# A change to a kernel

A Trainium2 kernel in raw Bass. Each change is traced through the code before it is run; then its result is given, and at the end why.

## The inputs

From the reference program:

~~~python
D_MODEL = 1024
BATCH = 1
SEQ = 256
DEPTH = 2
CTX_LEN = 256
GRID_W = 64
N_HEADS = 8
HEAD_DIM = 64
ATT_W = N_HEADS * HEAD_DIM
WIN_ROWS = 8
WIN_COLS = 16
HY_W = 512
HY_ORDER = 2
HY_SHORT = 3
HY_EMB = 33
HY_BANDS = (HY_EMB - 1) // 2
HY_FILT = 64
HY_DECAY_TARGET = 1e-2
HY_FAST_PCT = 0.3
HY_SLOW_PCT = 1.5
HY_MAX_DECAY = math.log(HY_DECAY_TARGET) / HY_FAST_PCT
HY_MIN_DECAY = math.log(HY_DECAY_TARGET) / HY_SLOW_PCT
HY_DECAY_SHIFT = 0.05
PROJ_W = 3 * ATT_W + 3 * HY_W + 2 * D_MODEL
D_FF = 2816
N_EXPERTS = 8
TOP_K = 2
N_DENSE = (DEPTH + 1) // 2
N_MOE = DEPTH // 2
N_MOD = 6
EPS = 1e-6
kernel_name = "hybrid_na_hyena_moe_dit_block"
_drawn_inputs = setup_inputs
def setup_inputs(seed: int = 0) -> dict:
    key = jax.random.key(seed)
    ks = jax.random.split(key, 32)
    f32 = jnp.float32
    def nrm(k, shape, s):
        return s * jax.random.normal(k, shape, f32)
    D = D_MODEL
    return {
        'x': nrm(ks[0], (BATCH, SEQ, D), 1.0),
        'c': nrm(ks[1], (BATCH, D), 1.0),
        'ctx': nrm(ks[2], (BATCH, CTX_LEN, D), 1.0),
        'c_ctx': nrm(ks[3], (D,), 1.0),
        'w_mod': nrm(ks[4], (DEPTH, D, N_MOD * D), 0.5 * D ** -0.5),
        'b_mod': nrm(ks[5], (DEPTH, N_MOD * D), 0.02),
        'norm1_g': 1.0 + nrm(ks[6], (DEPTH, D), 0.02),
        'norm2_g': 1.0 + nrm(ks[7], (DEPTH, D), 0.02),
        'w_in': nrm(ks[8], (DEPTH, D, PROJ_W), D ** -0.5),
        'rpb': nrm(ks[9], (DEPTH, N_HEADS, 2 * WIN_ROWS - 1, 2 * WIN_COLS - 1), 0.1),
        'hy_conv_w': nrm(ks[10], (DEPTH, HY_SHORT, 3 * HY_W), HY_SHORT ** -0.5),
        'hy_conv_b': nrm(ks[11], (DEPTH, 3 * HY_W), 0.02),
        'hy_w1': nrm(ks[12], (DEPTH, HY_EMB, HY_FILT), HY_EMB ** -0.5),
        'hy_b1': nrm(ks[13], (DEPTH, HY_FILT), 0.1),
        'hy_w2': nrm(ks[14], (DEPTH, HY_FILT, HY_FILT), HY_FILT ** -0.5),
        'hy_b2': nrm(ks[15], (DEPTH, HY_FILT), 0.1),
        'hy_w3': nrm(ks[16], (DEPTH, HY_FILT, HY_ORDER * HY_W), 0.05 * HY_FILT ** -0.5),
        'hy_freq': 1.0 + nrm(ks[17], (DEPTH, 2, HY_FILT), 0.02),
        'hy_bias': nrm(ks[18], (DEPTH, HY_ORDER, HY_W), 0.5),
        'w_pa': nrm(ks[19], (DEPTH, ATT_W, D), ATT_W ** -0.5),
        'w_pb': nrm(ks[20], (DEPTH, HY_W, D), HY_W ** -0.5),
        'w_o': nrm(ks[21], (DEPTH, D, D), D ** -0.5),
        'ffn_w1': nrm(ks[22], (N_DENSE, D, D_FF), D ** -0.5),
        'ffn_w3': nrm(ks[23], (N_DENSE, D, D_FF), D ** -0.5),
        'ffn_w2': nrm(ks[24], (N_DENSE, D_FF, D), D_FF ** -0.5),
        'moe_router': nrm(ks[25], (N_MOE, D, N_EXPERTS), D ** -0.5),
        'moe_w1': nrm(ks[26], (N_MOE, N_EXPERTS, D, D_FF), D ** -0.5),
        'moe_w3': nrm(ks[27], (N_MOE, N_EXPERTS, D, D_FF), D ** -0.5),
        'moe_w2': nrm(ks[28], (N_MOE, N_EXPERTS, D_FF, D), D_FF ** -0.5),
        'final_g': 1.0 + nrm(ks[29], (D,), 0.02),
    }
def setup_inputs(seed=0):
    import zlib
    import numpy as np
    out = dict(_drawn_inputs(seed))
    spreads = {}
    factors = {'norm1_g': 6.966,
     'norm2_g': 15.917,
     'rpb': 48.185,
     'hy_conv_b': 8.0,
     'hy_b1': 3.435,
     'hy_b2': 2.899,
     'hy_freq': 8.0,
     'final_g': 8.87}
    for name, (base, spread) in spreads.items():
        noise = np.random.default_rng([zlib.crc32(name.encode()), seed]).standard_normal(out[name].shape)
        drawn = base * np.exp(spread * noise) if base else spread * noise
        out[name] = __import__('jax').numpy.asarray(drawn.astype(out[name].dtype))
    for name, factor in factors.items():
        out[name] = (out[name] * factor).astype(out[name].dtype)
    return out
~~~

## The kernel

This version passes the check below. Parts that the changes do not touch are left out, as marked.

~~~python
import math
from contextlib import ExitStack
import numpy as np
import concourse.bass as bass
from concourse import mybir
F32 = mybir.dt.float32
R32 = mybir.dt.float32r
U32 = mybir.dt.uint32
ALU = mybir.AluOpType
ACT = mybir.ActivationFunctionType
AX = mybir.AxisListType.X
P = 128
D = 1024
DK = D // P
L = 256
TOK = 2 * L
PROJ = 5120
ATT_W, HY_W = 512, 512
OFF_U, OFF_GA, OFF_GB = 1536, 3072, 4096
HEADS, HD = 8, 64
GRID, WIN = 64, 16
# ... lines 22 to 25 left out
BLK = 256
NB = FF // BLK
NFFT = 384
BINS = 96
EPS = 1e-6
SCALE = HD ** -0.5
NEG = -1e30
# ... lines 33 to 42 stand in the diff
NU = len(ORDER)
POS = {u: j for j, u in enumerate(ORDER)}
def slot_before(j, slots):
    return j - slots if j >= slots else max(q for q in range(NU) if q % slots == j % slots) - NU
# ... lines 47 to 53 stand in the diff
            base[l][name] = n
            n += count
    return base, n
def build(nc, t, out):
    base, n_units = unit_bases()
    top = ExitStack()
    with top:
        def sem(name):
            return top.enter_context(nc.semaphore(name))
        def sb(stack, name, shape, dt=F32):
            return stack.enter_context(nc.sbuf_tensor(name, shape, dt))
        X = sb(top, "x_residual", [P, DK, TOK])
        ident = sb(top, "ident", [P, P])
        flip = sb(top, "flip", [P, P])
        ones = sb(top, "ones", [P, P])
# ... lines 69 to 85 stand in the diff
        sq = sb(top, "squares", [P, 2, TOK])
        router = sb(top, "router", [P, DK, NE])
        RTH = sb(top, "router_hi", [P, DK, NE], R32)
        RTL = sb(top, "router_lo", [P, DK, NE], R32)
        PS = top.enter_context(nc.psum_tensor("psum", [P, 8, 512], F32))
        st = ExitStack()
# ... lines 92 to 104 stand in the diff
        hy = ExitStack()
        spec = sb(hy, "filter_spectra", [BINS, 2, 5, HY_W])
# ... lines 107 to 112 stand in the diff
        fw1 = sb(fl, "filter_w1", [33, 64])
        fw2 = sb(fl, "filter_w2", [64, 64])
# ... lines 115 to 121 stand in the diff
        Y = sb(cv, "product_spectrum", [BINS, 4, HY_W])
        pt = sb(cv, "product_terms", [BINS, 2, HY_W])
        zt = sb(cv, "conv_sum", [P, 4, L])
        cv.close()
# ... lines 126 to 131 left out
        bias = sb(at, "att_bias", [P, HEADS, 6 * GRID])
        mask = sb(at, "att_mask", [P, 6 * GRID])
        S = sb(at, "scores", [P, 2, TOK])
# ... lines 135 to 154 left out
        EH = sb(mo, "expert_hi", [P, SPLIT, 2048], R32)
# ... lines 156 to 166 left out
        GL = sb(mo, "gathered_lo", [P, DK, P], R32)
# ... lines 168 to 172 left out
        TL = sb(mo, "midT_lo", [P, 2, P], R32)
# ... lines 174 to 185 left out
        tri = sb(mo, "before", [P, P])
        iot = sb(mo, "iota", [P, L])
        mo.close()
        consts_in = sem("consts_in")
        x_in = sem("x_in")
        filt_in = sem("filt_in")
        bias_in = sem("bias_in")
        raw_in = [sem("raw_in0"), sem("raw_in1")]
        hi_done = sem("hi_done")
        lo_done = sem("lo_done")
# ... lines 196 to 207 stand in the diff
        y_t, y_vt, y_d, y_y, y_i, y_z = (sem("y_" + s) for s in ("t", "vt", "d", "y", "i", "z"))
        y_hi, y_lo = sem("y_hi"), sem("y_lo")
        a_s, a_sc, a_ex, a_t, a_pt, a_o = (sem("a_" + s) for s in ("s", "sc", "ex", "t", "pt", "o"))
        a_on, a_ot, a_hi, a_lo = (sem("a_" + s) for s in ("on", "ot", "hi", "lo"))
        a_flip, a_bias = sem("a_flip"), sem("a_bias")
        m_sig, m_sum, m_hi, m_lo = (sem("m_" + s) for s in ("sig", "sum", "hi", "lo"))
        up_silu, up_mid, up_hi, up_lo = (sem("up_" + s) for s in ("silu", "mid", "hi", "lo"))
# ... lines 215 to 226 left out
        evb, n = [{}, {}], 0
# ... lines 228 to 234 left out
        items_before = [0, 16, 32, 48, 56]
        block = top.enter_context(nc.Block())
        @block.sync
        def _(sp):
            def load(u, s, dst, src):
                sp.dma_start(dst, src).then_inc(raw_in[s], 16)
            def free(u):
                if not isinstance(u, int) or u >= 2:
                    sp.wait_ge(lo_done, u - 1)
            def std(w, col):
# ... lines 245 to 260 stand in the diff
                with sp.Fori(0, QKV_U // 2) as i:
                    for s in range(2):
                        free(b["qkv"] + 2 * i + s)
                        load(0, s, raw_std(s), std(t["w_in"][l], (2 * i + s) * BLK))
# ... lines 265 to 275 left out
                if l == 0:
                    with sp.Fori(0, NB) as i:
                        for s, w in enumerate(("ffn_w1", "ffn_w3")):
                            free(b["up"] + 2 * i + s)
# ... lines 280 to 285 stand in the diff
                                 .rearrange("(k p) c -> p k c", p=P))
            sp.wait_ge(lo_done, n_units)
            sp.wait_ge(unit_done, n_units)
            def experts(g):
                with sp.Fori(0, NE) as e:
                    E0 = g * NE + e
                    for j, (kind, b) in enumerate(ORDER):
                        sp.wait_ge(e_lo, NU + NU * E0 + slot_before(j, RAW) + 1)
                        dst = eraw[:, j % RAW, :]
                        if kind < 2:
                            w = t["moe_w1"] if kind == 0 else t["moe_w3"]
                            src = w[bass.ds(e * D, D), b * BLK:(b + 1) * BLK].rearrange("(k p) c -> p k c", p=P)
                            dst = dst.rearrange("p (k c) -> p k c", k=DK)
                        else:
                            src = t["moe_w2"][bass.ds(e * FF + b * BLK, BLK), :].rearrange("(k p) c -> p k c", p=P)
                            dst = dst.rearrange("p (k c) -> p k c", k=2)
                        sp.dma_start(dst, src).then_inc(e_in[j % RAW], 16)
            experts(0)
            sp.wait_ge(flag_ready, 1)
            with sp.If(sp.value_load(overi[0:1, 0:1], min_val=0, max_val=1) == 1):
                experts(1)
            sp.wait_ge(o_ready, DK)
            sp.dma_start(out.rearrange("(k p) t -> p k t", p=P), X[:, :, L:TOK]).then_inc(out_done, 16)
            sp.wait_ge(out_done, 16)
        @block.gpsimd
        def _(pool):
            def load(dst, src, s):
                pool.dma_start(dst, src).then_inc(s, 16)
            small = [(cvec[:], t["cc"]), (ident[:], t["ident"]), (flip[:], t["flip"]), (bmod[:], t["b_mod"]),
                     (g1[:], t["norm1_g"]), (g2[:], t["norm2_g"]), (gf[:], t["final_g"]),
                     (cw[:], t["hy_conv_w"]), (cb[:], t["hy_conv_b"]), (hyb[:], t["hy_bias"]),
                     (router[:], t["moe_router"])]
# ... lines 318 to 335 stand in the diff
                rp = t["rpb"]
                for h in range(HEADS):
                    for half in range(2):
# ... lines 339 to 341 left out
            pool.wait_ge(unit_done, n_units)
# ... lines 343 to 345 left out
        def _(act):
            A = nc.scalar.activation
            def hi(u, s, half):
                act.wait_ge(raw_in[s], 16 * half + 16)
                if not isinstance(u, int) or u >= 2:
                    act.wait_ge(unit_done, u - 1)
                A(WH[:, s, :], raw[:, s, :], ACT.Copy).then_inc(hi_done, 1)
# ... lines 353 to 356 left out
            def ahead_loop(b, i, stride, n):
                u0 = b + n + 2
                hi(u0 + stride * i, n % 2, u0 // 2 + (stride // 2) * i)
            def norm_roots(q):
                c0 = norm_c0[q]
                if q == 0:
                    act.wait_ge(x_in, 32)
                elif q < 4:
                    act.wait_ge(evac, (None, evb[0]["wo"] + WO_U, evb[0]["down"] + DK, evb[1]["wo"] + WO_U)[q])
                for k in range(DK):
                    if 8 * q + k >= 2:
                        act.wait_ge(n_pe, 8 * q + k - 1)
                    if q and k < 2:
                        act.wait_ge(n_lo, items_before[q])
                    A(sq[:, k % 2, c0:TOK], X[:, k, c0:TOK], ACT.Square).then_inc(n_sq, 1)
# ... lines 372 to 377 stand in the diff
                    for s in streams:
# ... lines 379 to 424 stand in the diff
                        ahead_loop(b["u"], i, 2, n)
                        act.wait_ge(unit_done, b["u"] + 2 * i + n + 1)
                        for j in range(2):
# ... lines 428 to 433 stand in the diff
                        act.wait_ge(y_t, n + 1)
                        if n:
# ... lines 436 to 439 left out
                        if o == 1:
                            act.wait_ge(y_z, n + 1)
                            A(OHH[:, :, s * L:(s + 1) * L], zt[:, :, :], ACT.Copy).then_inc(y_hi, 1)
# ... lines 443 to 446 left out
                def probs_out(n, width):
# ... lines 448 to 450 left out
                    A(PT[:, n % 2, 0:width], PS[:, 2 + n % 2, 0:width], ACT.Copy).then_inc(a_pt, 1)
# ... lines 452 to 466 left out
                mb = 4 * l
                if l == 0:
                    act.nop().then_inc(m_sig, 1)
                with act.Fori(0, 2) as i:
                    for n in range(6):
# ... lines 472 to 474 left out
                        if kind < 2:
                            act.wait_ge(m_lo, mb + 2 * i + pair + 1)
                            dst = sga if kind == 0 else sgb
# ... lines 478 to 564 left out
        def _(dve):
            V_ = nc.vector
            TT, TS, STT = V_.tensor_tensor, V_.tensor_scalar, V_.scalar_tensor_tensor
            chain = Chain(dve, dve_chain)
            link = chain.link
# ... lines 570 to 576 stand in the diff
                link(V_.reciprocal(rs[:, c0:TOK], rs[:, c0:TOK]))
                todo = [(k, s) for k in range(DK) for s in streams]
                first = items_before[q]
                def low(j):
                    k, s = todo[j]
# ... lines 582 to 588 stand in the diff
                    if j >= 2:
                        dve.wait_ge(n_lo, it - 1)
                    STT(sq[:, it % 2, 0:L], X[:, k, s * L:(s + 1) * L], scale[:, k, s:s + 1],
# ... lines 592 to 609 stand in the diff
            for l in range(2):
# ... lines 611 to 653 stand in the diff
                    for n in range(2):
                        lo(b["u"] + 2 * i + n + 2, n)
                        for j in range(2):
# ... lines 657 to 659 left out
                            row = U[:, bass.ds(m, 1), :].rearrange("p m (s t) -> p (m s) t", s=2)
# ... lines 661 to 665 left out
                        last.then_inc(evac, 1)
                    chain.exit()
                dve.wait_ge(evac, evb[l]["qkv"])
                for o in range(2):
                    for s in range(l, 2):
# ... lines 671 to 688 left out
                        cols = slice(s * L, (s + 1) * L)
# ... lines 690 to 693 left out
                        dst = zt[:, :, :] if o else U[:, 0:4, cols]
# ... lines 695 to 746 left out
                with dve.Fori(0, 2) as i:
                    chain.enter(i, 2, 2)
                    for n in range(6):
                        pair, kind = n // 3, n % 3
                        lo(b["merge"] + 6 * i + n + 2, n % 2)
                        if kind == 2:
                            q = 4 * l + 2 * i + pair
                            dve.wait_ge(unit_done, b["merge"] + 6 * i + n + 1)
# ... lines 755 to 757 left out
                            TT(sga[:, :, c0:TOK], sga[:, :, c0:TOK], sgb[:, :, c0:TOK], ALU.add).then_inc(m_sum, 1)
                            dve.wait_ge(m_hi, q + 1)
                            mm = bass.ds(2 * (2 * i + pair), 2)
                            TT(ML[:, mm, c0:TOK], sga[:, :, c0:TOK], MH[:, mm, c0:TOK].bitcast(F32), ALU.subtract).then_inc(m_lo, 1)
                    chain.exit()
                for n in range(WO_U):
                    if l == 0 or n < 2:
                        lo(b["wo"] + n + 2, n % 2)
                    dve.wait_ge(unit_done, b["wo"] + n + 1)
                    for j in range(2):
# ... lines 768 to 774 stand in the diff
                    norm_lo(1, SHIFT2, na2, HH, HL)
                    for s_ in (up_mid, up_lo):
                        dve.nop().then_inc(s_, 1)
                    with dve.Fori(0, NB) as i:
# ... lines 779 to 781 left out
                        dve.wait_ge(unit_done, b["up"] + 2 * i + 2)
                        TT(sq[:, :, :], sq[:, :, :], PS[:, 2:4, :], ALU.mult).then_inc(up_mid, 1)
                        dve.wait_ge(up_hi, i + 1)
                        TT(MDL[:, bass.ds(2 * i, 2), :], sq[:, :, :], MDH[:, bass.ds(2 * i, 2), :].bitcast(F32),
                           ALU.subtract).then_inc(up_lo, 1)
                    with dve.Fori(0, DK // 2) as i:
                        for mm in range(2):
                            for s in range(2):
                                lo(b["down"] + 4 * i + 2 * mm + s + 2, s)
                            dve.wait_ge(unit_done, b["down"] + 4 * i + 2 * mm + 2)
                            for s in range(2):
                                cols = slice(s * L, (s + 1) * L)
                                xm = X[:, bass.ds(2 * i + mm, 1), cols].rearrange("p m t -> p (m t)")
# ... lines 795 to 800 stand in the diff
                dve.wait_ge(r_pe, c + 1)
                link(V_.tensor_copy(logits[:, c, :], PS[:, c, 0:NE]))
                link(V_.max(tv[:, c, :], logits[:, c, :]))
                link(V_.max_index(ti[:, c, :], tv[:, c, :], logits[:, c, :]))
                V_.tensor_copy(tif[:, c, :], ti[:, c, :])
                TT(gt[:, c, 0:1], tv[:, c, 1:2], tv[:, c, 0:1], ALU.subtract).then_inc(r_mask, 1)
            dve.wait_ge(bias_in, 16 * 36)
            for c in range(2):
# ... lines 809 to 816 left out
                TT(msk[:, c, :], oh[:, c, 0, :], oh[:, c, 1, :], ALU.add).then_inc(r_mask, 1)
# ... lines 818 to 829 left out
            def experts(g):
# ... lines 831 to 852 left out
                def expert(e, last):
                    E0 = g * NE + e
                    for j, (kind, b) in enumerate(ORDER):
                        if kind == 0 and b:
                            turned(E0, b - 1)
                        if kind == 1:
                            dve.wait_ge(e_silu, NB * E0 + b + 1)
                            dve.wait_ge(e_use, NU + NU * E0 + j + 1)
                            TT(mid[:], sil[:], PS[:, 1, 0:BLK], ALU.mult).then_inc(e_mid, 1)
# ... lines 862 to 870 left out
                    V_.tensor_copy(yexp[:, 512:D], PS[:, 4, :]).then_inc(y_ev, 1)
                    if not last:
                        gathered(E0 + 1)
                    for r in range(4):
# ... lines 875 to 881 stand in the diff
                        for j in range(SPLIT - 2, SPLIT):
                            elo(E0 + 1, j)
# ... lines 884 to 892 left out
            dve.wait_ge(n_rt, 5)
            link(V_.reciprocal(rs[:, L:TOK], rs[:, L:TOK]))
            for k in range(DK):
                STT(X[:, k, L:TOK], X[:, k, L:TOK], gf[:, k:k + 1], rs[:, L:TOK], ALU.mult, ALU.mult).then_inc(o_ready, 1)
        @block.tensor
        def _(pe):
            MM, TR = nc.tensor.matmul, nc.tensor.transpose
# ... lines 900 to 903 left out
            def ready(u):
                pe.wait_ge(lo_done, u + 1)
            def cols(s, k, j):
                a = k * BLK + j * P
                return slice(a, a + P)
            def features(s, banks, c0, xh, xl, ks=range(DK), wk=None):
                for j in range(2):
                    for n, k in enumerate(ks):
                        w = n if wk is None else wk + n
                        last = mm3(PS[:, banks + j, c0:TOK], WH[:, s, cols(s, w, j)], WL[:, s, cols(s, w, j)],
                                   xh[:, k, c0:TOK], xl[:, k, c0:TOK], n == 0, n == len(ks) - 1)
                return last
            def norm_sums(q):
                c0 = norm_c0[q]
# ... lines 918 to 982 stand in the diff
                        if o:
                            pe.wait_ge(y_z, n - (2 - l) + 1)
# ... lines 985 to 1087 left out
                if l == 0:
                    pe.wait_ge(n_lo, items_before[1] + 16)
                    with pe.Fori(0, NB) as i:
                        ready(b["up"] + 2 * i)
                        pe.wait_ge(up_silu, i + 1)
                        features(0, 0, 0, HH, HL).then_inc(unit_done, 1)
                        ready(b["up"] + 2 * i + 1)
                        pe.wait_ge(up_mid, i + 1)
                        features(1, 2, 0, HH, HL).then_inc(unit_done, 1)
                    pe.wait_ge(up_lo, NB + 1)
                    with pe.Fori(0, DK // 2) as i:
                        for mm in range(2):
                            pe.wait_ge(evac, evb[l]["down"] + 2 * i + mm - 1)
                            for s in range(2):
                                ready(b["down"] + 4 * i + 2 * mm + s)
                                for n in range(11):
                                    w = slice(n * P, (n + 1) * P)
                                    k = 11 * s + n
# ... lines 1106 to 1111 stand in the diff
                x_ = slice(c * P, (c + 1) * P)
                for k in range(DK):
                    MM(PS[:, c, 0:NE], RH[:, k, x_], RTH[:, k, :], start=k == 0, stop=False)
# ... lines 1115 to 1122 left out
            MM(PS[:, 6, 0:NE], ones[:], msk[:, 1, :], start=False, stop=True).then_inc(r_rank, 1)
# ... lines 1124 to 1129 left out
            def experts(g):
# ... lines 1131 to 1142 left out
                def gather(e):
                    for q in range(2):
                        for k in range(4):
                            for c in range(2):
                                ins = MM(PS[:, 5 + q, k * P:(k + 1) * P], mo_ht[:, c, (4 * q + k) * P:(4 * q + k + 1) * P],
# ... lines 1148 to 1151 left out
                def up(E0, kind, b):
                    j = POS[(kind, b)]
                    pe.wait_ge(e_lo, NU + NU * E0 + j + 1)
                    for k in range(DK):
# ... lines 1156 to 1159 left out
                        ins = MM(o, GL[:, k, :], EH[:, j % SPLIT, w], start=False, stop=k == DK - 1)
                    ins.then_inc(e_use, 1)
                def turn_mid(E0, b):
                    pe.wait_ge(e_mid, NB * E0 + b + 2)
                    for k in range(2):
                        ins = TR(PS[:, 2, k * P:(k + 1) * P], mid[:, k * P:(k + 1) * P], ident[:])
# ... lines 1166 to 1216 left out
class Chain:
    def __init__(self, eng, sem):
        self.eng, self.sem, self.n, self.i, self.per = eng, sem, 0, None, 0
    def enter(self, i, per, trips):
        self.i, self.per, self.trips, self.start = i, per, trips, self.n
    def exit(self):
        assert self.n - self.start == self.per, (self.n - self.start, self.per)
        self.i, self.n = None, self.start + self.per * self.trips
    def link(self, ins):
        ins.then_inc(self.sem, 1)
        self.n += 1
        self.eng.wait_ge(self.sem, self.n if self.i is None else self.n + self.per * self.i)
# ... lines 1229 to 1235 left out
    decay = np.exp(-dist[:, None] * rates[None, :]) + 0.05
# ... lines 1237 to 1301 left out
~~~

## The check

Each version is built for the chip and then run in the instruction-level simulator with its race detector on. The run must end, and the outputs must be finite and agree with the reference within bounds. A version can fail by a data race, a semaphore race, a deadlock, NaN or inf, wrong values, a read of memory that it has not written, or a refusal by the build. The simulator fills memory that was never written with NaN and refuses most reads of bytes that still belong to an earlier tile. The race detector takes semaphore waits and drains, with what follows from them, as order. Queue order serves between TensorE's matmuls and transposes, except in the row-tile case below; on another engine it does not order a compute instruction's write after an earlier compute instruction's read, whatever the distance. It also counts as data races, when nothing orders them, two engines on one PSUM bank and 32-partition quadrant, reads included; two matmuls from different row tiles of one tiling mode into one bank and quadrant; and two Pool instructions in which different Q7 cores both read or both write the same 16 partitions, the cores being counted from each operand's start partition. A wait on an engine's compute instruction covers its earlier compute instructions. Most reads of SBUF or PSUM bytes last written under another tensor's name are refused, padding included.

## Change 1, to the kernel above

~~~diff
--- before.py
+++ after.py
@@ -33,10 +33,13 @@
 MAGIC = 1.5 * 2.0 ** 23
 TWO_PI_PARTS = (6.28125, 0.0019350051879882812, 3.0199157663446036e-07)
 PI_CLIP = 3.1415925
-TAPB = (0, 1, 5, 6)
+TAPB = (0, 4)
 SCB = (7, 0, 1, 2)
 N_SMALL, N_FILT = 11, 9
 MOD_U, U_U, QKV_U, MERGE_U, WO_U, UP_U, DOWN_U = 24, 6, 6, 12, 4, 22, 16
+MRING = 3
+MCH = 48
+MODB = (4, 5, 7)
 SHIFT1, SCALE1, GATE1, SHIFT2, SCALE2, GATE2 = range(6)
 RAW, SPLIT = 6, 4
 ORDER = [(0, 0), (1, 0)] + [u for b in range(1, NB) for u in ((0, b), (1, b), (2, b - 1))] + [(2, NB - 1)]
@@ -47,7 +50,7 @@
 def unit_bases():
     base, n = [{}, {}], 0
     for l in range(2):
-        stages = [("mod", MOD_U), ("u", U_U), ("qkv", QKV_U), ("merge", MERGE_U), ("wo", WO_U)]
+        stages = [("u", U_U), ("qkv", QKV_U), ("merge", MERGE_U), ("wo", WO_U)]
         if l == 0:
             stages += [("up", UP_U), ("down", DOWN_U)]
         for name, count in stages:
@@ -69,17 +72,14 @@
         eps = sb(top, "eps", [P, 1])
         cvec = sb(top, "cvec", [P, DK, 2])
         svec = sb(top, "svec", [P, DK, 2])
-        SH = sb(top, "silu_c_hi", [P, DK, P], R32)
-        SL = sb(top, "silu_c_lo", [P, DK, P], R32)
-        mrow = sb(top, "modulation_rows", [2, 2, BLK])
-        bmod = sb(top, "b_mod", [P, 2, 48])
+        bmod = sb(top, "b_mod", [P, 2 * MCH])
         g1 = sb(top, "norm1_g", [P, 2, DK])
         g2 = sb(top, "norm2_g", [P, 2, DK])
         gf = sb(top, "final_g", [P, DK])
         cw = sb(top, "conv_w", [P, 2, 3, 12])
         cb = sb(top, "conv_b", [P, 2, 12])
         hyb = sb(top, "hyena_bias", [P, 2, 2, 4])
-        mod = sb(top, "modulation", [P, 48, 2])
+        mod = sb(top, "modulation", [P, 2 * MCH, 2])
         na1 = sb(top, "norm1_scale", [P, DK, 2])
         na2 = sb(top, "norm2_scale", [P, DK, 2])
         rs = sb(top, "rms", [P, TOK])
@@ -92,13 +92,15 @@
         raw = sb(st, "raw_units", [P, 2, 2048])
         WH = sb(st, "units_hi", [P, 2, 2048], R32)
         WL = sb(st, "units_lo", [P, 2, 2048], R32)
+        m1 = ExitStack()
+        mraw1 = sb(m1, "mod1_units", [P, MRING, 2048])
+        m1.close()
         HH = sb(st, "h_hi", [P, DK, TOK], R32)
         HL = sb(st, "h_lo", [P, DK, TOK], R32)
         mix = ExitStack()
         fi = ExitStack()
         decay = sb(fi, "decay", [P, 2, 2, HY_W])
         fw3 = sb(fi, "filter_w3", [64, 2, HY_W])
-        taps = sb(fi, "filter_taps", [P, 2, HY_W])
         fi.close()
         OHH = sb(mix, "hyena_out_hi", [P, 4, TOK], R32)
         OHL = sb(mix, "hyena_out_lo", [P, 4, TOK], R32)
@@ -107,6 +109,9 @@
         dftf = sb(hy, "dft_forward", [P, 2, 4 * BINS])
         dftk = sb(hy, "dft_filter", [P, 2, 5 * BINS])
         dfti = sb(hy, "dft_inverse", [BINS, 4, L])
+        m0 = ExitStack()
+        mraw0 = sb(m0, "mod0_units", [P, MRING, 2048])
+        m0.close()
         U = sb(hy, "hyena_u", [P, 12, TOK])
         fl = ExitStack()
         posT = sb(fl, "positions", [33, L])
@@ -115,7 +120,9 @@
         fb = sb(fl, "filter_vectors", [64, 4])
         arg = sb(fl, "sine_argument", [64, 2, L])
         turns = sb(fl, "sine_turns", [64, L])
+        part = sb(fl, "sine_part", [64, L])
         act1 = sb(fl, "filter_act", [64, 2, L])
+        taps = sb(fl, "filter_taps", [P, 2, 2, HY_W])
         fl.close()
         cv = ExitStack()
         VT = sb(cv, "tokens_major", [P, 2, HY_W])
@@ -196,12 +203,12 @@
         unit_done = sem("unit_done")
         evac = sem("evac")
         dve_chain = sem("dve_chain")
-        act_chain = sem("act_chain")
+        pool_chain = sem("pool_chain")
         s_ready = sem("s_ready")
-        sl_ready = sem("sl_ready")
-        md_row, md_tr, md_out = (sem("md_" + n_) for n_ in ("row", "turn", "out"))
+        m_in = [sem(f"m_in{n_}") for n_ in range(MRING)]
+        md_pe, md_out = sem("md_pe"), sem("md_out")
         setup_done = sem("setup_done")
-        f_pe, f_dv, f_ac = sem("f_pe"), sem("f_dv"), sem("f_ac")
+        f_pe, f_po, f_ac, f_dv = (sem("f_" + s) for s in ("pe", "po", "ac", "dv"))
         n_sq, n_pe, n_rt = sem("n_sq"), sem("n_pe"), sem("n_rt")
         n_t, n_hi, n_lo = sem("n_t"), sem("n_hi"), sem("n_lo")
         c_ac = sem("c_ac")
@@ -245,16 +252,21 @@
                 return w[:, bass.ds(col, BLK)].rearrange("(k p) c -> p k c", p=P)
             def raw_std(s):
                 return raw[:, s, :].rearrange("p (k c) -> p k c", k=DK)
+            def mod_load(l, u, n):
+                dst = (mraw0, mraw1)[l][:, n, :].rearrange("p (k c) -> p k c", k=DK)
+                sp.dma_start(dst, std(t["w_mod"][l], u * BLK)).then_inc(m_in[n], 16)
             for l in range(2):
                 b = base[l]
-                for s in range(2):
-                    free(b["mod"] + s)
-                    load(0, s, raw_std(s), std(t["w_mod"][l], BLK * s))
-                with sp.Fori(1, MOD_U // 2) as i:
+                if l == 0:
+                    for n in range(MRING):
+                        mod_load(0, n, n)
                     for s in range(2):
-                        free(b["mod"] + 2 * i + s)
-                        load(0, s, raw_std(s), std(t["w_mod"][l], (2 * i + s) * BLK))
-                with sp.Fori(0, U_U // 2) as i:
+                        load(0, s, raw_std(s), std(t["w_in"][l], OFF_U + s * BLK))
+                    with sp.Fori(1, MOD_U // MRING) as i:
+                        for n in range(MRING):
+                            sp.wait_ge(md_pe, MRING * i + n - MRING + 1)
+                            mod_load(0, MRING * i + n, n)
+                with sp.Fori(1 - l, U_U // 2) as i:
                     for s in range(2):
                         free(b["u"] + 2 * i + s)
                         load(0, s, raw_std(s), std(t["w_in"][l], OFF_U + (2 * i + s) * BLK))
@@ -280,6 +292,11 @@
                             load(0, s, raw_std(s), std(t[w], i * BLK))
                     with sp.Fori(0, DK) as i:
                         for s in range(2):
+                            if s == 1:
+                                sp.wait_ge(unit_done, b["down"])
+                                for n in range(MRING):
+                                    sp.wait_ge(md_pe, MOD_U + MRING * i + n - MRING + 1)
+                                    mod_load(1, MRING * i + n, n)
                             free(b["down"] + 2 * i + s)
                             load(0, s, raw[:, s, 0:11 * P].rearrange("p (k c) -> p k c", k=11),
                                  t["ffn_w2"][s * 11 * P:(s + 1) * 11 * P, bass.ds(i * P, P)]
@@ -318,18 +335,36 @@
             assert len(small) == N_SMALL
             for dst, src in small:
                 load(dst, src, consts_in)
-            load(X[:, :, 0:L], t["ctxT"].rearrange("(k p) t -> p k t", p=P), x_in)
-            load(X[:, :, L:TOK], t["xT"].rearrange("(k p) t -> p k t", p=P), x_in)
+            chain = Chain(pool, pool_chain)
+            link = chain.link
+            TS = nc.gpsimd.tensor_scalar
+            def sine_argument(l, j):
+                pool.wait_ge(f_ac, 14 * l + 2 * j + 1)
+                a = arg[:, j, :]
+                link(TS(a, a, fb[:, 2 * j + 1:2 * j + 2], None, ALU.mult))
+                link(TS(turns[:], a, 1.0 / (2 * math.pi), MAGIC, ALU.mult, ALU.add))
+                link(TS(turns[:], turns[:], MAGIC, None, ALU.subtract))
+                for c in TWO_PI_PARTS:
+                    link(TS(part[:], turns[:], -c, None, ALU.mult))
+                    link(nc.gpsimd.tensor_tensor(a, a, part[:], ALU.add))
+                TS(a, a, PI_CLIP, -PI_CLIP, ALU.min, ALU.max).then_inc(f_po, 1)
             for l in range(2):
                 if l == 1:
-                    pool.wait_ge(unit_done, base[1]["mod"])
+                    pool.wait_ge(unit_done, base[1]["u"])
                     pool.wait_ge(evac, evb[0]["down"] + DK)
-                filt = [(dftf[:], t["dftf"]), (dftk[:], t["dftk"]), (dfti[:], t["dfti"]), (posT[:], t["posT"]),
-                        (decay[:], t["decay"]), (fw1[:], t["hy_w1"][l]), (fw2[:], t["hy_w2"][l]),
-                        (fw3[:], t["hy_w3"][l].rearrange("f (o c) -> f o c", o=2)), (fb[:], t["fvec"][l])]
+                filt = [(posT[:], t["posT"]), (fw1[:], t["hy_w1"][l]), (fw2[:], t["hy_w2"][l]), (fb[:], t["fvec"][l]),
+                        (fw3[:], t["hy_w3"][l].rearrange("f (o c) -> f o c", o=2)),
+                        (decay[:], t["decay"]), (dftk[:], t["dftk"]), (dftf[:], t["dftf"]), (dfti[:], t["dfti"])]
                 assert len(filt) == N_FILT
                 for dst, src in filt:
                     load(dst, src, filt_in)
+                if l == 0:
+                    load(X[:, :, 0:L], t["ctxT"].rearrange("(k p) t -> p k t", p=P), x_in)
+                    load(X[:, :, L:TOK], t["xT"].rearrange("(k p) t -> p k t", p=P), x_in)
+                    pool.wait_ge(consts_in, 16 * N_SMALL)
+                pool.wait_ge(filt_in, 16 * N_FILT * (l + 1))
+                for j in range(2):
+                    sine_argument(l, j)
                 pool.wait_ge(y_z, (4 if l == 0 else 6))
                 pool.wait_ge(y_lo, (2 if l == 0 else 3))
                 load(mask[:], t["mask"], bias_in)
@@ -372,6 +407,7 @@
                 act.wait_ge(n_pe, 8 * q + 8)
                 A(rs[:, c0:TOK], PS[:, 7, c0:TOK], ACT.Sqrt, bias=eps[:, 0:1], scale=1.0 / D).then_inc(n_rt, 1)
             def norm_hi(q, shift, hh):
+                mb = MCH * (q // 2) + shift * DK
                 streams = range(1 if q == 3 else 0, 2)
                 it = items_before[q]
                 for k in range(DK):
@@ -379,46 +415,36 @@
                         act.wait_ge(n_t, it + 1)
                         dst = hh[:, k, 0:L] if q == 3 else hh[:, k, s * L:(s + 1) * L]
                         A(dst, sq[:, it % 2, 0:L], ACT.Identity,
-                          bias=mod[:, shift * DK + k, s:s + 1]).then_inc(n_hi, 1)
+                          bias=mod[:, mb + k, s:s + 1]).then_inc(n_hi, 1)
                         if q == 3:
                             A(mo_h[:, k, :], sq[:, it % 2, 0:L], ACT.Identity,
-                              bias=mod[:, shift * DK + k, s:s + 1]).then_inc(n_hi, 1)
+                              bias=mod[:, mb + k, s:s + 1]).then_inc(n_hi, 1)
                         it += 1
             act.wait_ge(consts_in, 16 * N_SMALL)
-            act.wait_ge(setup_done, 4)
-            A(svec[:], cvec[:], ACT.Silu).then_inc(act_chain, 1)
-            act.wait_ge(act_chain, 1)
-            A(SH[:, :, 0:2], svec[:], ACT.Copy).then_inc(s_ready, 1)
+            act.wait_ge(setup_done, 2)
+            A(svec[:], cvec[:], ACT.Silu).then_inc(s_ready, 1)
             A(RTH[:], router[:], ACT.Copy).then_inc(r_split, 1)
-            cb_seen = 0
+            for s in range(2):
+                hi(s, s, 0)
+            def spectra_out(l):
+                for q in range(10):
+                    act.wait_ge(f_pe, 13 * l + 4 + q)
+                    A(spec[:, q // 5, q % 5, :], PS[0:BINS, q % 8, :], ACT.Copy).then_inc(f_ac, 1)
             conv_items = 0
             att_n = att_q = 0
             for l in range(2):
                 b = base[l]
                 c0 = 0 if l == 0 else L
+                if l == 1:
+                    norm_roots(2)
                 for j in range(2):
-                    act.wait_ge(f_dv, 4 * l + j + 1)
+                    act.wait_ge(f_pe, 13 * l + j + 1)
+                    A(arg[:, j, :], PS[0:64, 6, 0:L], ACT.Identity, bias=fb[:, 2 * j:2 * j + 1]).then_inc(f_ac, 1)
+                    act.wait_ge(f_po, 2 * l + j + 1)
                     A(act1[:, j, :], arg[:, j, :], ACT.Sin).then_inc(f_ac, 1)
-                for o in range(2):
-                    act.wait_ge(f_pe, 5 * l + 4 + o)
-                    for g in range(5):
-                        last = A(spec[:, o, g, :], PS[0:BINS, g, :], ACT.Copy)
-                    last.then_inc(f_ac, 1)
-                def mod_row(i, n):
-                    act.wait_ge(unit_done, b["mod"] + 2 * i + n + 1)
-                    act.wait_ge(md_tr, MOD_U * l + 2 * i + n + 1)
-                    A(mrow[:, n, :], PS[0:2, n, 0:BLK], ACT.Copy).then_inc(md_row, 1)
-                if l == 0:
-                    hi(0, 0, 0)
-                    hi(1, 1, 0)
-                    for n in range(2):
-                        hi(2 + n, n, 1)
-                        mod_row(0, n)
-                with act.Fori(1 - l, MOD_U // 2) as i:
-                    for n in range(2):
-                        ahead_loop(b["mod"], i, 2, n)
-                        mod_row(i, n)
-                norm_roots(2 * l)
+                if l == 0:
+                    norm_roots(0)
+                    spectra_out(0)
                 norm_hi(2 * l, SHIFT1, HH)
                 with act.Fori(0, U_U // 2) as i:
                     for n in range(2):
@@ -428,6 +454,8 @@
                             m = 4 * i + 2 * n + j
                             A(U[:, m, c0:TOK], PS[:, 2 * n + j, c0:TOK], ACT.Identity,
                               bias=cb[:, l, bass.ds(m, 1)], scale=cw[:, l, 1, bass.ds(m, 1)]).then_inc(c_ac, 1)
+                if l == 1:
+                    spectra_out(1)
                 for o in range(2):
                     for s in range(1 if l else 0, 2):
                         n = conv_items
@@ -570,7 +598,15 @@
             def lo(u, s):
                 dve.wait_ge(hi_done, u + 1)
                 TT(WL[:, s, :], raw[:, s, :], WH[:, s, :].bitcast(F32), ALU.subtract).then_inc(lo_done, 1)
-            def norm_lo(q, shift, scale, hh, hl):
+            def mod_out(l, i):
+                for n in range(MRING):
+                    u = MOD_U * l + MRING * i + n
+                    dve.wait_ge(md_pe, u + 1)
+                    m = bass.ds(2 * u, 2)
+                    TT(mod[:, m, :], PS[:, MODB[n], 0:4].rearrange("p (m s) -> p m s", s=2),
+                       bmod[:, m].unsqueeze(2).to_broadcast([P, 2, 2]), ALU.add).then_inc(md_out, 1)
+            def norm_lo(q, shift, scale, hh, hl, between=None):
+                mb = MCH * (q // 2) + shift * DK
                 c0 = norm_c0[q]
                 streams = range(1 if q == 3 else 0, 2)
                 dve.wait_ge(n_rt, q + 1)
@@ -582,7 +618,7 @@
                     it = first + j
                     dve.wait_ge(n_hi, it + 1 if q < 3 else first + 2 * (j + 1))
                     dst = slice(0, L) if q == 3 else slice(s * L, (s + 1) * L)
-                    STT(hl[:, k, dst], sq[:, it % 2, 0:L], mod[:, shift * DK + k, s:s + 1],
+                    STT(hl[:, k, dst], sq[:, it % 2, 0:L], mod[:, mb + k, s:s + 1],
                         hh[:, k, dst].bitcast(F32), ALU.add, ALU.subtract).then_inc(n_lo, 1)
                 for j, (k, s) in enumerate(todo):
                     it = first + j
@@ -592,18 +628,18 @@
                         rs[:, s * L:(s + 1) * L], ALU.mult, ALU.mult).then_inc(n_t, 1)
                     if j:
                         low(j - 1)
+                    if between:
+                        between(j)
                 low(len(todo) - 1)
             V_.memset(ones[:], 1.0).then_inc(setup_done, 1)
             V_.memset(eps[:], EPS).then_inc(setup_done, 1)
-            V_.memset(SH[:].bitcast(F32), 0.0).then_inc(setup_done, 1)
-            V_.memset(SL[:].bitcast(F32), 0.0).then_inc(setup_done, 1)
-            dve.sem_inc(md_out, 2)
             dve.sem_inc(evac, 2)
-            dve.wait_ge(setup_done, 4)
-            dve.wait_ge(s_ready, 1)
-            TT(SL[:, :, 0:2], svec[:], SH[:, :, 0:2].bitcast(F32), ALU.subtract).then_inc(sl_ready, 1)
+            dve.wait_ge(setup_done, 2)
             dve.wait_ge(r_split, 1)
             TT(RTL[:], router[:], RTH[:].bitcast(F32), ALU.subtract).then_inc(r_split, 1)
+            for s in range(2):
+                lo(s, s)
+            dve.wait_ge(consts_in, 16 * N_SMALL)
             dve.wait_ge(x_in, 32)
             conv_items = conv_c = 0
             att_n = att_q = 0
@@ -611,43 +647,28 @@
                 b = base[l]
                 c0 = 0 if l == 0 else L
                 ns = 2 - l
-                dve.wait_ge(filt_in, 16 * N_FILT * (l + 1))
-                for j in range(2):
-                    dve.wait_ge(f_pe, 5 * l + j + 1)
-                    a = arg[:, j, :]
-                    link(TS(a, PS[0:64, 7, 0:L], fb[:, 2 * j:2 * j + 1], fb[:, 2 * j + 1:2 * j + 2], ALU.add, ALU.mult))
-                    link(TS(turns[:], a, 1.0 / (2 * math.pi), MAGIC, ALU.mult, ALU.add))
-                    link(TS(turns[:], turns[:], MAGIC, None, ALU.subtract))
-                    for c in TWO_PI_PARTS:
-                        link(STT(a, turns[:], -c, a, ALU.mult, ALU.add))
-                    TS(a, a, PI_CLIP, -PI_CLIP, ALU.min, ALU.max).then_inc(f_dv, 1)
-                dve.wait_ge(f_pe, 5 * l + 3)
-                for o in range(2):
-                    if o:
-                        dve.wait_ge(f_pe, 5 * l + 4)
-                    for pc in range(2):
-                        last = TT(taps[:, pc, :], PS[:, TAPB[2 * o + pc], :], decay[:, pc, o, :], ALU.mult)
-                    last.then_inc(f_dv, 1)
-                def mod_out(i, n):
-                    dve.wait_ge(md_tr, MOD_U * l + 2 * i + n + 3)
-                    m = bass.ds(4 * i + 2 * n, 2)
-                    TT(mod[:, m, :], PS[:, 2 + n, 0:4].rearrange("p (m s) -> p m s", s=2),
-                       bmod[:, l, m].unsqueeze(2).to_broadcast([P, 2, 2]), ALU.add).then_inc(md_out, 1)
-                if l == 0:
-                    dve.wait_ge(consts_in, 16 * N_SMALL)
-                    for n in range(4):
-                        lo(n, n % 2)
-                        if n >= 2:
-                            mod_out(0, n - 2)
-                with dve.Fori(1 - l, MOD_U // 2) as i:
-                    for n in range(2):
-                        lo(b["mod"] + 2 * i + n + 2, n)
-                        mod_out(i, n)
-                dve.wait_ge(md_out, 2 + MOD_U * (l + 1))
-                for s in range(2):
-                    link(STT(na1[:, :, s], mod[:, SCALE1 * DK:(SCALE1 + 1) * DK, s], 1.0, g1[:, l, :], ALU.add, ALU.mult))
-                    link(STT(na2[:, :, s], mod[:, SCALE2 * DK:(SCALE2 + 1) * DK, s], 1.0, g2[:, l, :], ALU.add, ALU.mult))
-                norm_lo(2 * l, SHIFT1, na1, HH, HL)
+                def decayed(l):
+                    dve.wait_ge(f_pe, 13 * l + 3)
+                    for o in range(2):
+                        for pc in range(2):
+                            TT(taps[:, o, pc, :], PS[:, TAPB[l] + 2 * o + pc, :], decay[:, pc, o, :],
+                               ALU.mult).then_inc(f_dv, 1)
+                def norm_scale(scale, which, g):
+                    for s in range(2):
+                        link(STT(scale[:, :, s], mod[:, MCH * l + which * DK:MCH * l + (which + 1) * DK, s], 1.0,
+                                 g[:, l, :], ALU.add, ALU.mult))
+                if l == 0:
+                    for i in range(3):
+                        mod_out(0, i)
+                    decayed(0)
+                    dve.wait_ge(md_out, 3 * MRING)
+                norm_scale(na1, SCALE1, g1)
+                norm_lo(2 * l, SHIFT1, na1, HH, HL, lambda j: mod_out(0, 3 + j // 3) if l == 0 and j % 3 == 2 else None)
+                if l == 0:
+                    dve.wait_ge(md_out, MOD_U)
+                if l == 1:
+                    decayed(1)
+                norm_scale(na2, SCALE2, g2)
                 Ust = U[:, :, :].rearrange("p m (s t) -> p m s t", s=2)
                 with dve.Fori(0, U_U // 2) as i:
                     chain.enter(i, 4, U_U // 2)
@@ -768,7 +789,7 @@
                         for s in range(l, 2):
                             m = 2 * n + j
                             cols = slice(s * L, (s + 1) * L)
-                            last = STT(X[:, m, cols], PS[:, 2 * (n % 2) + j, cols], mod[:, GATE1 * DK + m, s:s + 1],
+                            last = STT(X[:, m, cols], PS[:, 2 * (n % 2) + j, cols], mod[:, MCH * l + GATE1 * DK + m, s:s + 1],
                                        X[:, m, cols], ALU.mult, ALU.add)
                     last.then_inc(evac, 1)
                 if l == 0:
@@ -795,6 +816,8 @@
                                 last = STT(xm, PS[:, mm, cols], mod[:, bass.ds(GATE2 * DK + 2 * i + mm, 1), s],
                                            xm, ALU.mult, ALU.add)
                             last.then_inc(evac, 1)
+                            mod_out(1, 2 * i + mm)
+                    dve.wait_ge(md_out, 2 * MOD_U)
                 else:
                     norm_lo(3, SHIFT2, na2, RH, RL)
             for c in range(2):
@@ -875,7 +898,7 @@
                         dve.wait_ge(sc_pe, 4 * E0 + r + 5)
                         for j in range(2):
                             f = 2 * r + j
-                            ins = STT(X[:, f, L:TOK], PS[:, SCB[r], j * L:(j + 1) * L], mod[:, GATE2 * DK + f, 1:2],
+                            ins = STT(X[:, f, L:TOK], PS[:, SCB[r], j * L:(j + 1) * L], mod[:, MCH + GATE2 * DK + f, 1:2],
                                       X[:, f, L:TOK], ALU.mult, ALU.add)
                         ins.then_inc(sc_ev, 1)
                     if not last:
@@ -918,65 +941,74 @@
                 for k in range(DK):
                     pe.wait_ge(n_sq, 8 * q + k + 1)
                     MM(PS[:, 7, c0:TOK], ones[:], sq[:, k % 2, c0:TOK], start=k == 0, stop=k == DK - 1).then_inc(n_pe, 1)
-            pe.wait_ge(setup_done, 4)
+            def mod_units(l, i):
+                for n in range(MRING):
+                    pe.wait_ge(m_in[n], 16 * (MOD_U // MRING * l + i + 1))
+                    if l or not isinstance(i, int) or i:
+                        pe.wait_ge(md_out, MOD_U * l + MRING * i + n - MRING + 1)
+                    for j in range(2):
+                        for k in range(DK):
+                            last = MM(PS[:, MODB[n], 2 * j:2 * j + 2], (mraw0, mraw1)[l][:, n, cols(0, k, j)],
+                                      svec[:, k, :], start=k == 0, stop=k == DK - 1)
+                    last.then_inc(md_pe, 1)
+            def hyena_inputs(l):
+                with pe.Fori(0, U_U // 2) as i:
+                    for n in range(2):
+                        ready(base[l]["u"] + 2 * i + n)
+                        pe.wait_ge(evac, evb[l]["u"] + 2 * i + n - 1)
+                        features(n, 2 * n, L * l, HH, HL).then_inc(unit_done, 1)
+                pe.wait_ge(evac, evb[l]["qkv"])
+            pe.wait_ge(setup_done, 2)
+            pe.wait_ge(s_ready, 1)
             conv_items = 0
             att_n = att_q = 0
             for l in range(2):
                 b = base[l]
                 c0 = 0 if l == 0 else L
+                if l == 1:
+                    pe.wait_ge(md_out, 2 * MOD_U)
+                    norm_sums(2)
                 pe.wait_ge(filt_in, 16 * N_FILT * (l + 1))
-                MM(PS[0:64, 7, 0:L], fw1[:], posT[:], start=True, stop=True).then_inc(f_pe, 1)
-                pe.wait_ge(f_ac, 4 * l + 1)
-                MM(PS[0:64, 7, 0:L], fw2[:], act1[:, 0, :], start=True, stop=True).then_inc(f_pe, 1)
-                pe.wait_ge(f_ac, 4 * l + 2)
+                MM(PS[0:64, 6, 0:L], fw1[:], posT[:], start=True, stop=True).then_inc(f_pe, 1)
+                if l == 0:
+                    mod_units(0, 0)
+                pe.wait_ge(f_ac, 14 * l + 2)
+                MM(PS[0:64, 6, 0:L], fw2[:], act1[:, 0, :], start=True, stop=True).then_inc(f_pe, 1)
+                if l == 0:
+                    mod_units(0, 1)
+                pe.wait_ge(f_ac, 14 * l + 4)
+                if l == 1:
+                    pe.wait_ge(n_rt, 3)
                 for o in range(2):
                     for pc in range(2):
-                        last = MM(PS[:, TAPB[2 * o + pc], :], act1[:, 1, pc * P:(pc + 1) * P], fw3[:, o, :], start=True, stop=True)
+                        last = MM(PS[:, TAPB[l] + 2 * o + pc, :], act1[:, 1, pc * P:(pc + 1) * P], fw3[:, o, :],
+                                  start=True, stop=True)
                 last.then_inc(f_pe, 1)
-                for o in range(2):
-                    pe.wait_ge(f_dv, 4 * l + 3 + o)
-                    if o:
-                        pe.wait_ge(f_ac, 4 * l + 3)
-                    for g in range(5):
-                        for c in range(2):
-                            last = MM(PS[0:BINS, g, :], dftk[:, c, g * BINS:(g + 1) * BINS], taps[:, c, :], start=c == 0, stop=c == 1)
+                if l == 0:
+                    mod_units(0, 2)
+                    pe.wait_ge(md_out, 3 * MRING)
+                    norm_sums(0)
+                    pe.wait_ge(n_rt, 1)
+                else:
+                    pe.wait_ge(n_lo, items_before[2] + 16)
+                    hyena_inputs(1)
+                pe.wait_ge(f_dv, 4 * l + 4)
+                for q in range(10):
+                    if q >= 8:
+                        pe.wait_ge(f_ac, 14 * l + 4 + q - 7)
+                    o, g = q // 5, q % 5
+                    for c in range(2):
+                        last = MM(PS[0:BINS, q % 8, :], dftk[:, c, g * BINS:(g + 1) * BINS], taps[:, o, c, :],
+                                  start=c == 0, stop=c == 1)
                     last.then_inc(f_pe, 1)
-                pe.wait_ge(sl_ready, 1)
-                pe.wait_ge(f_ac, 4 * l + 4)
-                def mod_unit(u, n):
-                    ready(b["mod"] + u)
-                    for k in range(DK):
-                        w = slice(k * BLK, (k + 1) * BLK)
-                        MM(PS[:, n, 0:BLK], SH[:, k, :], WH[:, n, w], start=k == 0, stop=False)
-                        MM(PS[:, n, 0:BLK], SL[:, k, :], WH[:, n, w], start=False, stop=False)
-                        last = MM(PS[:, n, 0:BLK], SH[:, k, :], WL[:, n, w], start=False, stop=k == DK - 1)
-                    last.then_inc(unit_done, 1)
-                def mod_turn(u, n):
-                    pe.wait_ge(md_row, MOD_U * l + u + 1)
-                    pe.wait_ge(md_out, MOD_U * l + u + 1)
-                    for j in range(2):
-                        last = MM(PS[:, 2 + n, 2 * j:2 * j + 2], mrow[:, n, j * P:(j + 1) * P], ident[0:2, 0:2],
-                                  start=True, stop=True)
-                    last.then_inc(md_tr, 1)
-                if l == 0:
-                    pe.sem_inc(md_tr, 2)
-                mod_unit(0, 0)
-                with pe.Fori(0, MOD_U // 2 - 1) as i:
-                    mod_unit(2 * i + 1, 1)
-                    mod_turn(2 * i, 0)
-                    mod_unit(2 * i + 2, 0)
-                    mod_turn(2 * i + 1, 1)
-                mod_unit(MOD_U - 1, 1)
-                for n in range(2):
-                    mod_turn(MOD_U - 2 + n, n)
-                norm_sums(2 * l)
-                pe.wait_ge(n_lo, items_before[2 * l] + 16)
-                with pe.Fori(0, U_U // 2) as i:
-                    for n in range(2):
-                        ready(b["u"] + 2 * i + n)
-                        pe.wait_ge(evac, evb[l]["u"] + 2 * i + n - 1)
-                        features(n, 2 * n, c0, HH, HL).then_inc(unit_done, 1)
-                pe.wait_ge(evac, evb[l]["qkv"])
+                if l == 0:
+                    pe.wait_ge(f_ac, 12)
+                    with pe.Fori(3, MOD_U // MRING) as i:
+                        mod_units(0, i)
+                    pe.wait_ge(n_lo, 16)
+                pe.wait_ge(f_ac, 14 * l + 14)
+                if l == 0:
+                    hyena_inputs(0)
                 for o in range(2):
                     for s in range(l, 2):
                         n = conv_items
@@ -1106,6 +1138,7 @@
                                     last = mm3(PS[:, mm, :], WH[:, s, w], WL[:, s, w], MDH[:, k, :], MDL[:, k, :],
                                                k == 0, k == FK - 1)
                                 last.then_inc(unit_done, 1)
+                            mod_units(1, 2 * i + mm)
             pe.wait_ge(n_lo, 56)
             pe.wait_ge(r_split, 2)
             for c in range(2):
~~~

### Trace

1. Hunks in order.
- Constants: `TAPB = (0, 4)`, `MRING = 3`, `MCH = 48`, `MODB = (4, 5, 7)`.
- `unit_bases` drops "mod".
- SBUF: SH, SL, mrow go; `bmod` and `mod` become 96 columns; `mraw1` overlays HH/HL, `mraw0` overlays U; `taps` doubles and moves to `fl`; `part` is new.
- Semaphores: `m_in`, `md_pe`, `pool_chain`, `f_po` arrive.
- SP: modulation ring loads.
- Pool: sine argument, load order.
- ACT: bias into `arg`, `spectra_out`, `MCH` offsets.
- DVE: `mod_out`, `between`, `decayed`, `norm_scale`.
- PE: `mod_units`, `hyena_inputs`, new order, mod units inside down.

2. Does `mraw0` reach beyond U? `[P, MRING, 2048]` is 3*2048*4 = 24576 bytes; U is 12*512*4 = 24576. They coincide exactly, so `posT`, `arg` and `taps`, which lie after U, are untouched. U is first written by ACT after `unit_done >= b["u"] + 1`, which PE raises after every `mod_units(0, ..)` matmul. The overlay is ordered.

3. `mraw1` (24576 bytes) over HH (16384) and the first 8192 bytes of HL. The loads follow `sp.wait_ge(unit_done, b["down"])`, hence all up matmuls that read HH/HL. The next writer of HH is `norm_hi(2)`, which waits `n_t`; DVE raises that after `md_out >= 48`, so after every `md_pe`. HL is then rewritten whole by 16 items. No stale name is read.

4. Layer 0 ring. SP issues units 0,1,2 and raw units 0,1, then for i=1, n=0 waits `md_pe >= 1`; i=4, n=1 waits 11 (unit 10 done, same slot); i=7, n=2 waits 21 (unit 20). PE waits `m_in[n] >= 16*(i+1)`, with one load in flight per slot, so partial increments cannot mix. The bank wait is `md_out >= 3i+n-2`: i=1 gives 1,2,3; i=7 gives 19,20,21. Each equals the previous unit in that bank.

5. Can layer 0 lock? PE runs fw1, mod 0, waits `f_ac >= 2`, fw2, mod 1, waits 4, taps, mod 2, waits `md_out >= 9`. DVE reaches `mod_out(0,0)` after lo(0), lo(1) and `x_in`; ACT does hi(0), hi(1) before its filter loop, and Pool issues X before its sine waits. Then `norm_sums(0)`, `n_rt`, ten spectra, `f_ac >= 12`, mod 3..7. DVE calls `between` at j=2,5,8,11,14, giving i=3..7, exactly the five remaining. ACT reaches `norm_hi(0)` after `spectra_out(0)`, which needs only `f_pe` up to 13, raised before mod 3. Spectrum q=8 needs only its q=0 evacuation. No cycle appears.

6. Filter counts. Per layer `f_ac` is 2+2+10 = 14, `f_pe` 3+10 = 13, `f_po` 2, `f_dv` 4. Waits `14l+2`, `14l+4`, `14l+14`, `13l+3` and `13l+4+q` agree. Bank reuse: q=8 waits `14l+5`, the evacuation of q=0; q=9 waits `14l+6`.

7. PSUM in layer 0. Taps sit in 0..3, sine in 6, modulation in 4,5,7. `norm_sums(0)` takes bank 7 after `md_out >= 9`; spectra take 7 after `n_rt >= 1`, 4 and 5 after the same `md_out`, 0..3 after `f_dv >= 4`, 6 after `f_ac >= 4`. Mod 3 waits `f_ac >= 12`, which is q=7 evacuated. The Trainium skill says any two engines on one bank and quadrant collide, reads included; each pair here has a wait. Two column groups in one modulation bank run one after the other, so the second start clearing bits costs no open sum.

8. Layer 1. `norm_sums(2)` in bank 7 follows `md_out >= 48`. Taps in 4..7 follow `n_rt >= 3` and `f_ac >= 18`. `hyena_inputs(1)` uses 0..3, beside DVE's reads of 4..7. Spectra follow `evac >= evb[1]["qkv"]` and `f_dv >= 8`. ACT runs `spectra_out(1)` after the U loop, which matches PE. DVE runs `decayed(1)` before its U loop. No cycle.

9. Down loop. At i=0 SP waits `md_pe >= 22+n`, already met; at i=1 it waits 25+n, so `mod_units(1,0)`, which follows down units 0 and 1, both already loaded. At i=7 it waits 43+n. PE's `2*i + mm` covers 0..7, as does DVE's `mod_out`. Down accumulates in banks 0 and 1, apart from 4,5,7. Bank 7's last ACT read is `norm_roots(1)`, before `n_lo`, before up.

10. Pool arithmetic. All operands are in SBUF from partition 0, so each Q7 core keeps its own partitions; every dependent step is linked by a wait. `fb`, `turns` and `part` are loaded or written before reading. The formula splits add-bias (ACT) and multiply (Pool); the product and sum forms match the old fused steps. Sin waits `f_po`.

11. Removed waits. DVE's `filt_in` for `decay` is replaced by `f_pe >= 13l+3`, which PE raises after its own `filt_in`. PE's `ident` and `ones` are covered by `s_ready` and `setup_done >= 2`. Raw unit parity holds: 6, 6, 12, 4, 22, 16 are all even, and layer 1's u base is 66, whose half index is 33.

12. Indices. Unit u writes chunks 2u, 2u+1; units 0..8 cover 0..17, so SHIFT1 (0..7) and SCALE1 (8..15) are ready at `md_out >= 9`. `norm_scale(na2)` in layer 0 follows 24. Layer 1 uses `MCH * l`, the expert tail `MCH + GATE2 * DK`, down plain GATE2. `mb = MCH * (q // 2)` gives 0,0,48,48.

13. Does `(bmod[:], t["b_mod"])` still fit? The destination goes from `[P, 2, 48]` to `[P, 96]`, and no host hunk changes the source. The order of the 96 values is the same, so the data would be right. Whether the builder demands equal shapes, and what shape the host gives, lies in left-out lines. This remains open, as a refusal if at all.

14. Space: SH, SL and mrow free about 10 KiB; `fl` grows to about 16 KiB, below `cv` at 20 KiB. No overflow is indicated.

15. Weighing: every printed ordering closes. The riskiest access is the DMA of layer 1 weights over HH/HL, closed by `sp.wait_ge(unit_done, b["down"])`. The residual doubt is the flattened `bmod` load. A pass is forecast.

Verdict before the run: it passes the check (chance of passing: 70 in 100).

### Result

The version passed the check.

## Why change 1 passed

A near version failed with a data race:

~~~text
PsumBankConflict: PSUM bank conflict (core 0): DVE READ(psum) and the earlier PE WRITE(psum) both use PSUM bank 4, partitions 0-31, and nothing orders them: the earlier instruction is PE instruction #26 and engine DVE is only synchronized with PE instructions through #17.
Prior Instruction I-6002 :  PE Matmult out=[dt.float32@psum_set+2054:[[4096, 128], [1, 2]]] in=[dt.float32@svec_set:[[16, 128], [1, 2]], dt.float32@mod0_units_set+2176:[[6144, 128], [1, 128]]] start_tensor_calc=True stop_tensor_calc=False tile_size=(128, 128) tile_position=(0, 0) 
[cut]
~~~

From that version to this one:

~~~diff
--- before.py
+++ after.py
@@ -40,5 +40,5 @@
 MRING = 3
 MCH = 48
-MODB = 4
+MODB = (4, 5, 7)
 SHIFT1, SCALE1, GATE1, SHIFT2, SCALE2, GATE2 = range(6)
 RAW, SPLIT = 6, 4
@@ -604,5 +604,5 @@
                     dve.wait_ge(md_pe, u + 1)
                     m = bass.ds(2 * u, 2)
-                    TT(mod[:, m, :], PS[:, MODB, 4 * n:4 * n + 4].rearrange("p (m s) -> p m s", s=2),
+                    TT(mod[:, m, :], PS[:, MODB[n], 0:4].rearrange("p (m s) -> p m s", s=2),
                        bmod[:, m].unsqueeze(2).to_broadcast([P, 2, 2]), ALU.add).then_inc(md_out, 1)
             def norm_lo(q, shift, scale, hh, hl, between=None):
@@ -949,5 +949,5 @@
                     for j in range(2):
                         for k in range(DK):
-                            last = MM(PS[:, MODB, 4 * n + 2 * j:4 * n + 2 * j + 2], (mraw0, mraw1)[l][:, n, cols(0, k, j)],
+                            last = MM(PS[:, MODB[n], 2 * j:2 * j + 2], (mraw0, mraw1)[l][:, n, cols(0, k, j)],
                                       svec[:, k, :], start=k == 0, stop=k == DK - 1)
                     last.then_inc(md_pe, 1)
@@ -967,4 +967,5 @@
                 c0 = 0 if l == 0 else L
                 if l == 1:
+                    pe.wait_ge(md_out, 2 * MOD_U)
                     norm_sums(2)
                 pe.wait_ge(filt_in, 16 * N_FILT * (l + 1))
@@ -986,7 +987,7 @@
                 if l == 0:
                     mod_units(0, 2)
+                    pe.wait_ge(md_out, 3 * MRING)
                     norm_sums(0)
                     pe.wait_ge(n_rt, 1)
-                    pe.wait_ge(md_out, 3 * MRING)
                 else:
                     pe.wait_ge(n_lo, items_before[2] + 16)
@@ -1002,5 +1003,5 @@
                     last.then_inc(f_pe, 1)
                 if l == 0:
-                    pe.wait_ge(f_ac, 9)
+                    pe.wait_ge(f_ac, 12)
                     with pe.Fori(3, MOD_U // MRING) as i:
                         mod_units(0, i)
~~~

The easiest break is the overlap of PE filling one modulation unit while DVE adds the bias to the one before. From unit 3 on, `mod_units` waits only for `md_out >= MOD_U * l + MRING * i + n - MRING + 1`, which is three units back, and units 0 to 2 wait for no `md_out` at all, so units 0 and 1 are meant to overlap. `MODB = (4, 5, 7)` with `PS[:, MODB[n], ...]` puts them in different banks, and a bank is refilled only after DVE's `md_out` for its previous unit.

The near version kept one bank, `MODB = 4`, at columns `4 * n`. Its message names the PE write at `psum_set+2054`: bank 4 starts at 2048, and 6 is `4*1 + 2*1`, so n=1, j=1; `mod0_units_set+2176` is slot 1, k=0. If the fw1 matmul is PE #1, unit 0 is #2 to #17 and that write is #26. DVE had waited for `md_pe >= 1`, which covers #17, and its read is then likely unit 0's `mod_out`.

The deciding rule is stated in the check and on the Trainium skill's PSUM page: two engines on one bank and quadrant collide even at disjoint columns, so separate columns gave no protection. By that page the near version would raise `PSUM_COLLISION` on a chip if the accesses overlapped (not run).

The trace in hindsight. The forecast was right. Steps 4 and 7 decided it: step 4 matched the `md_out` waits 1,2,3 and 19,20,21 to the previous unit of the same bank, and step 7 followed banks 4, 5 and 7 through sums and spectra. Step 13 rested on left-out lines, the host shape of `b_mod`; the pass settles that the build accepts the load and that the values agree. Step 14's space estimate is settled too. Step 15 named the DMA over HH/HL as the riskiest access; the near version shows that the bank per ring slot was at least as delicate.

To carry over. When a ring lets TensorE run ahead of VectorE through PSUM, check that slots in flight together lie in different banks, not merely different columns, and that each bank's refill waits for its own previous reader.
